# A change to a kernel

A Trainium2 kernel in raw Bass. Each change is traced through the code before it is run; then its result is given, and at the end why.

## The inputs

From the reference program:

~~~python
D_MODEL = 1024
BATCH = 1
SEQ = 512
DEPTH = 2
GRID_W = 64
CTX_LEN = 256
EPS = 1e-6
N_MIXERS = 3
POOL_SLOT, ATTN_SLOT, SGU_SLOT = 0, 1, 2
N_POOL_LAYERS = len(range(POOL_SLOT, DEPTH, N_MIXERS))
N_ATTN_LAYERS = len(range(ATTN_SLOT, DEPTH, N_MIXERS))
N_SGU_LAYERS = len(range(SGU_SLOT, DEPTH, N_MIXERS))
CTX_LAST_READER = max([i for i in range(DEPTH) if i % N_MIXERS == ATTN_SLOT], default=-1)
POOL_WINDOWS = (2, 4, 8, 16)
POOL_GROUPS = len(POOL_WINDOWS)
POOL_CH = D_MODEL // POOL_GROUPS
HEAD_DIM = 64
N_Q_HEADS = D_MODEL // HEAD_DIM
N_KV_HEADS = 4
Q_PER_KV = N_Q_HEADS // N_KV_HEADS
Q_DIM = N_Q_HEADS * HEAD_DIM
KV_DIM = N_KV_HEADS * HEAD_DIM
QKV_DIM = Q_DIM + 2 * KV_DIM
ROPE_THETA = 10000.0
ROPE_AXIS_DIM = HEAD_DIM // 2
Q_BLOCK = 128
CHUNK = 128
SGU_WIDTH = D_MODEL
SGU_CH = 128
SGU_GROUPS = SGU_WIDTH // SGU_CH
N_EXPERT_GROUPS = 4
EXPERTS_PER_GROUP = 4
N_EXPERTS = N_EXPERT_GROUPS * EXPERTS_PER_GROUP
TOPK_IN_GROUP = 2
D_EXPERT = 256
def setup_inputs(seed=0):
    out = dict(first_inputs(seed))
    for name, value in second_inputs(seed + 1).items():
        if name != "x":
            out[name + "_2"] = value
    return out
def setup_inputs(seed=0):
    import zlib
    import numpy as np
    out = dict(_drawn_inputs(seed))
    spreads = {}
    factors = {'norm1_g': 4.539,
     'pool_ls': 3.415,
     'attn_qg': 8.0,
     'attn_kg': 8.0,
     'moe_brg': 20.754,
     'moe_bre': 37.401,
     'norm2_g': 6.733,
     'pool_b': 3.188,
     'ffn_conv_b_2': 20.933,
     'norm_gains_2': 4.614}
    for name, (base, spread) in spreads.items():
        noise = np.random.default_rng([zlib.crc32(name.encode()), seed]).standard_normal(out[name].shape)
        drawn = base * np.exp(spread * noise) if base else spread * noise
        out[name] = __import__('jax').numpy.asarray(drawn.astype(out[name].dtype))
    for name, factor in factors.items():
        out[name] = (out[name] * factor).astype(out[name].dtype)
    return out
~~~

## The kernel

This version passes the check below. Parts that the changes do not touch are left out, as marked.

~~~python
import numpy as np
import concourse.bass as bass
from concourse import mybir
F32 = mybir.dt.float32
BF16 = mybir.dt.bfloat16
I32 = mybir.dt.int32
U32 = mybir.dt.uint32
ALU = mybir.AluOpType
ACT = mybir.ActivationFunctionType
AX = mybir.AxisListType
NB0, NB1 = 27, 23
EPS = 1e-6
# ... lines 13 to 16 left out
CST = {}
def _lay(table, names):
    at = 0
    for name, n in names:
        table[name] = (at, n)
        at += n
# ... lines 23 to 29 stand in the diff
    class Mark:
        def __init__(self, sem, key, val):
            self.sem, self.key, self.val = sem, key, val
    class Engine:
        def __init__(self, eng, name):
            self.eng, self.name, self.sem, self.n, self.seen = eng, name, nc.alloc_semaphore("s_" + name), 0, {}
        def w(self, *marks):
            for m in marks:
                if m is not None and self.seen.get(m.key, 0) < m.val:
                    self.eng.wait_ge(m.sem, m.val)
                    self.seen[m.key] = m.val
            return self
        def d(self, ins):
            ins.then_inc(self.sem, 1)
            self.n += 1
            return Mark(self.sem, self.name, self.n)
        def last(self):
            return Mark(self.sem, self.name, self.n)
    class Dma:
        def __init__(self, name):
            self.sem, self.name, self.n = nc.alloc_semaphore("d_" + name), "d_" + name, 0
        def d(self, ins):
            ins.then_inc(self.sem, 16)
            self.n += 16
            return Mark(self.sem, self.name, self.n)
        def next(self):
            self.n += 16
            return Mark(self.sem, self.name, self.n)
# ... lines 58 to 60 left out
    T, V, S, G, Y = nc.tensor, nc.vector, nc.scalar, nc.gpsimd, nc.sync
    def join(*extra):
        marks = [e.last() for e in (pe, dve, act, pool)]
        for e in (pe, dve, act, pool):
            e.w(*[m for m in marks if m.val], *extra)
    def sb(name, n, dt=F32):
        return nc.alloc_sbuf_tensor(name, [128, n], dt)
    cst, vec = sb("cst", NCST), sb("vec", NVEC)
    XL, XC = nc.alloc_sbuf_tensor("XL", [128, 8, 512], F32), nc.alloc_sbuf_tensor("XC", [128, 8, 256], F32)
    HB = sb("HB", 6400)
    ring = sb("ring", CELL * CELLS)
# ... lines 72 to 79 stand in the diff
        return cst[:, CST[name][0]:CST[name][0] + CST[name][1]]
    def VC(name, i=0, n=None):
        a, m = VEC[name]
        return vec[:, a + i:a + i + (m - i if n is None else n)]
    def W(off, *shape):
        n = 1
        for s in shape:
            n *= s
        assert off + n <= NW, (off, shape)
        v = work[:, off:off + n]
        names = "abcd"[:len(shape)]
        if len(shape) > 1:
            v = v.rearrange("p (%s) -> p %s" % (" ".join(names), " ".join(names)),
                            **{c: s for c, s in zip(names[1:], shape[1:])})
        return v
    def view(base, off, *shape):
        n = 1
        for s in shape:
            n *= s
        v = base[:, off:off + n]
        names = "abcd"[:len(shape)]
        if len(shape) > 1:
            v = v.rearrange("p (%s) -> p %s" % (" ".join(names), " ".join(names)),
                            **{c: s for c, s in zip(names[1:], shape[1:])})
        return v
    cell_free = [[] for _ in range(CELLS)]
    cell_sem = [Dma(f"ring{i}") for i in range(CELLS)]
    sp_list = []
    ring_at = [0]
    class Unit:
        def __init__(self, src, n, reg=None):
            k = -(-n // CELL)
            at = ring_at[0]
            if k == 3:
                at += -at % 3
            if at % CELLS + k > CELLS:
                at += CELLS - at % CELLS
            self.c, self.k = at % CELLS, k
            ring_at[0] = at + k
            waits = [m for i in range(self.c, self.c + k) for m in cell_free[i]]
            for i in range(self.c, self.c + k):
                cell_free[i] = None
            self.ap = ring[:, self.c * CELL:self.c * CELL + n]
            self.m = cell_sem[self.c].next()
            sp_list.append((waits, self.ap, src, cell_sem[self.c].sem, reg))
        def v(self, *shape):
            return view(ring, self.c * CELL, *shape)
        def free(self, *marks):
            for i in range(self.c, self.c + self.k):
                cell_free[i] = list(marks)
    bank = [[] for _ in range(8)]
    def mm(out, l, r, start, stop):
        return T.matmul(out, l, r, start=start, stop=stop, skip_group_check=True)
# ... lines 133 to 176 stand in the diff
                                                 in0=mod[:, layer, 24 * k + 8:24 * k + 16, s], scalar=1.0,
                                                 in1=VC(g, layer * 8, 8), op0=ALU.add, op1=ALU.mult))
        if layer == 0:
            for s in range(2):
# ... lines 181 to 224 stand in the diff
        PT = W(3200, 8, 768)
        prev = None
        for g in range(4):
            h = 1 << g
            src = PH[:, 2 * g:2 * g + 2, :]
# ... lines 230 to 235 stand in the diff
                m = dve.w(m).d(V.tensor_tensor(dst[:, :, 0:n - d], src[:, :, 0:n - d], src[:, :, d:n], ALU.add))
                n -= d
                src = dst
            dve.w(m)
            for s, (a, o, L) in enumerate(((8, 0, 512), (536, 512, 256))):
                m = dve.d(V.scalar_tensor_tensor(
                    out=PT[:, 2 * g:2 * g + 2, o:o + L], in0=src[:, :, a - h:a - h + L], scalar=0.5 / h,
                    in1=x[:, :, a:a + L], op0=ALU.mult, op1=ALU.subtract))
                E = C("edge")[:, g * 16:g * 16 + 16]
                for at, t, k in ((0, 0, h), (8, L - h + 1, h - 1)):
# ... lines 246 to 248 left out
                    m1 = dve.d(V.tensor_tensor(tmp, src[:, :, a - h + t:a - h + t + k],
                                               E[:, at:at + k].unsqueeze(1).to_broadcast([128, 2, k]), ALU.mult))
                    m = dve.w(m, m1).d(V.tensor_tensor(PT[:, 2 * g:2 * g + 2, o + t:o + t + k], tmp,
                                                       x[:, :, a + t:a + t + k], ALU.subtract))
            pe.w(m, u.m)
            for mo in range(2):
                c = 2 * g + mo
                for s, (o, L, X) in enumerate(((0, 512, XL), (512, 256, XC))):
# ... lines 257 to 261 left out
                    mp = pe.d(i)
                    y = W(9600 + (s * 2 + c % 2) * 512, L)
                    ma = act.w(mp, prev).d(S.activation(y, PS[:, b, 0:L], ACT.Identity,
# ... lines 265 to 273 stand in the diff
    d_xs = [Dma(f"xs_{i}") for i in range(3)]
    d_ys = [Dma(f"ys_{i}") for i in range(2)]
    d_ga = [Dma(f"ga{i}") for i in range(4)]
    blk = nc.alloc_sbuf_tensor("blk", [128, 32], I32)
    slot = nc.alloc_sbuf_tensor("slot", [128, 2, 6], I32)
    gate = nc.alloc_sbuf_tensor("gate", [128, 2, 6], F32)
    zero_mark = []
    def clear_slots(after):
        z = W(NW - 1024, 1024)
        m = dve.w(*after).d(V.memset(z, 0.0))
        act.w(m)
        zero_mark.append(d_xs0.d(S.dma_start(XS.rearrange("(b p) n -> p b n", p=128),
                                             z.unsqueeze(1).to_broadcast([128, NB0, 1024]))))
# ... lines 287 to 294 stand in the diff
        segs = ((0, 512, 4), (512, 256, 5))[:len(streams)]
        wr = VC("wr", layer * 160, 160).rearrange("p (k e) -> p k e", e=20)
# ... lines 297 to 302 stand in the diff
                                            ALU.add))
            bank[b] = [ml]
        for t in range(nt):
            if t == 1:
                pe.w(ml, *bank[6])
                for q in range(nt):
                    i = T.transpose(PS[:, 6, q * 20:q * 20 + 20], lt[0:20, q * 128:(q + 1) * 128], ident[0:20, 0:20])
                m_l = pe.d(i)
            for hf in range(2):
                b = (2 * t + hf) % 4
                pe.w(*bank[b])
                for i in range(4):
                    q = T.transpose(PS[:, b, i * 128:(i + 1) * 128], H[:, hf * 4 + i, t * 128:(t + 1) * 128], ident)
                m = pe.d(q)
                mt.append(act.w(m).d(S.activation(htok[:, t, hf * 512:(hf + 1) * 512], PS[:, b, :], ACT.Copy)))
                bank[b] = [mt[-1]]
        at = [6912]
        def new(*shape):
            n = 1
            for s in shape:
                n *= s
            v = W(at[0], *shape)
            at[0] += n
            return v
        def bc(x, axis, shape):
            return x.unsqueeze(axis).to_broadcast([128, *shape])
        L = new(nt, 20)
        chain = [dve.w(m_l).d(V.tensor_copy(L, PS[:, 6, 0:nt * 20].rearrange("p (t e) -> p t e", e=20)))]
        bank[6] = [chain[0]]
# ... lines 332 to 335 left out
        def first_max(x, val, onehot):
# ... lines 337 to 339 left out
            mx = new(nt)
# ... lines 341 to 354 left out
        step(V.scalar_tensor_tensor(out=e2, in0=O1, scalar=-3e38, in1=ein, op0=ALU.mult, op1=ALU.add))
# ... lines 356 to 387 left out
        step(V.tensor_scalar(base, base, 128.0, None, ALU.mult))
        pos, xx, sl = new(nt, 16), new(nt, 16), new(nt)
        step(V.tensor_tensor(pos, PS[:, 4, 0:nt * 16].rearrange("p (t e) -> p t e", e=16), bc(base, 1, (nt, 16)),
                             ALU.add))
        bank[4] = bank[5] = [chain[0]]
        for i, Si in enumerate((S1, S2)):
            step(V.tensor_tensor(xx, Si.rearrange("p t g e -> p t (g e)"), pos, ALU.mult))
            step(V.tensor_reduce(sl, xx, AX.X, ALU.add))
# ... lines 396 to 398 left out
        step(V.tensor_tensor(cmpb, bc(end, 1, (NB, 16)), C("iota")[:, 0:NB].unsqueeze(2).to_broadcast([128, NB, 16]),
                             ALU.is_le))
        step(V.tensor_reduce(be, cmpb, AX.X, ALU.add))
        step(V.tensor_scalar(be, be, 15.0, 16.0 * layer, ALU.min, ALU.add))
        step(V.tensor_copy(blk[:, 0:NB], be))
        m_blk = chain[0]
        pool.w(*mt, m_slot, *zero_mark, *(xs_done))
        sc_marks = []
        for t in range(nt):
            for i in range(2):
                dd_ = d_sc[2 * t + i]
                sc_marks.append(dd_.d(G.indirect_dma_start(
                    XS[:, :], bass.IndirectOffsetOnAxis(slot[:, i, t:t + 1].bitcast(U32), 0), htok[:, t, :], None)))
        if filler is not None:
            filler()
        o = 9216
        xs = [W(o + i * 1024, 1024) for i in range(3)]
# ... lines 416 to 425 stand in the diff
        def load(b):
            q = d_xs[b % 3]
            m = q.next()
            sp_list.append(([*sc_marks, xs_use.get(b - 3)], xs[b % 3], XS[b * 128:(b + 1) * 128, :], q.sem, None))
            xs_m[b] = m
            units[b] = Unit(A["wexp"], 6144, reg=(blk, b, m_blk))
        def turn(b):
            mks = []
            for hf in range(2):
                k = hf
                pe.w(xs_m[b], *bank[k])
                for i in range(4):
                    q = T.transpose(PS[:, k, i * 128:(i + 1) * 128], xs[b % 3][:, (hf * 4 + i) * 128:(hf * 4 + i + 1) * 128],
                                    ident)
# ... lines 440 to 449 left out
        def up(b):
# ... lines 451 to 457 left out
            m1 = act.w(m, hd_m.get(b - 2)).d(S.activation(sg[b % 2], PS[:, k, 0:256], ACT.Silu))
            hd_m[b] = dve.w(m1, m).d(V.tensor_tensor(hd[b % 2], sg[b % 2], PS[:, k, 256:512], ALU.mult))
            bank[k] = [hd_m[b]]
        def down(b):
# ... lines 462 to 470 left out
            ms = []
            for hf in range(2):
                k = 6 + hf
                pe.w(*bank[k])
                for c in range(2):
                    i = mm(PS[:, k, :], hT[b % 2][:, c, :], w[:, c, hf * 512:(hf + 1) * 512], c == 0, c == 1)
# ... lines 477 to 480 left out
                else:
                    mk = act.w(m, y_use.get(b - 2)).d(S.activation(dst, PS[:, k, :], ACT.Copy))
                bank[k] = [mk]
                ms.append(mk)
            u.free(m)
            q = d_ys[b % 2]
            act.w(*ms)
            y_use[b] = q.d(S.dma_start(YS[b * 128:(b + 1) * 128, :], yb[b % 2]))
        for b in range(min(2, NB)):
            load(b)
        turn(0)
        for b in range(NB):
            up(b)
            if b:
# ... lines 495 to 497 left out
            if b + 1 < NB:
                turn(b + 1)
        down(NB - 1)
        xs_done.clear()
        xs_done.extend(xs_m.values())
        join(y_use[NB - 1], y_use[NB - 2])
        ytok = W(0, 6, 1024)
        gb = [W(6144 + i * 1024, 1024) for i in range(4)]
        use = [None, None]
        tm = []
        for t in range(nt):
            gm = []
            pool.w(use[t % 2])
            for i in range(2):
                n = 2 * (t % 2) + i
                gm.append(d_ga[n].d(G.indirect_dma_start(
                    gb[n], None, YS[:, :], bass.IndirectOffsetOnAxis(slot[:, i, t:t + 1].bitcast(U32), 0))))
            n = 2 * (t % 2)
            m = dve.w(gm[0]).d(V.tensor_scalar(ytok[:, t, :], gb[n], gate[:, 0, t:t + 1], None, ALU.mult))
            use[t % 2] = dve.w(gm[1], m).d(V.scalar_tensor_tensor(
                out=ytok[:, t, :], in0=gb[n + 1], scalar=gate[:, 1, t:t + 1], in1=ytok[:, t, :],
                op0=ALU.mult, op1=ALU.add))
            tm.append(use[t % 2])
        for c in range(8):
            for s in streams:
                X, ts_ = ((XL, range(4)), (XC, range(4, 6)))[s]
                b = (c % 2) * 2 + s
                pe.w(*bank[b], *[tm[t] for t in ts_])
                for i, t in enumerate(ts_):
                    q = T.transpose(PS[:, b, i * 128:(i + 1) * 128], ytok[:, t, c * 128:(c + 1) * 128], ident)
                m = pe.d(q)
                n = len(ts_) * 128
# ... lines 530 to 536 stand in the diff
        Tb = [[W(o + 1536 + (2 * i + h) * 768, 6, 128) for h in range(2)] for i in range(2)]
        st = W(o + 1536 + 3072, 2, 2, 3)
        p_use, t_use, pm, tmk = [None, None], {}, {}, {}
        rot = [0]
        def chain(u, h):
# ... lines 542 to 545 left out
            P = Pb[h]
            if bias is not None:
                b1, b2 = bias(p, t, h)
                dve.w(m, p_use[h]).d(V.tensor_tensor(P[:, 0:512], s3[:, 0:512], b1, ALU.add))
                m = dve.d(V.tensor_tensor(P[:, 512:768], s3[:, 512:768], b2, ALU.add))
                bank[2 * h] = bank[2 * h + 1] = [m]
                s3 = P
            m1 = dve.w(m).d(V.tensor_reduce(x[:, 0:1], s3, AX.X, ALU.max, negate=True))
            m2 = act.w(m1, p_use[h]).d(S.activation(P, s3, ACT.Exp, bias=x[:, 0:1], accum_out=x[:, 1:2]))
# ... lines 555 to 592 left out
        for u in range(N):
# ... lines 594 to 596 left out
            turn(u, 1)
            if u + 1 < N:
                chain(u + 1, 1)
# ... lines 600 to 607 stand in the diff
        rope = W(8704, 2, 512)
        m_rope = d_rope.d(S.dma_start(rope, A["rope"]))
        o = 9728
        sq = [W(o + i * 512, 512) for i in range(2)]
# ... lines 612 to 615 left out
        mz = dve.d(V.memset(K, 0.0))
        mq = dve.d(V.tensor_scalar(qs, VC("qg"), 0.125, None, ALU.mult))
        count = [0]
        hold = {}
        def head_norm(m, b, n, g, with_rope, outs):
# ... lines 621 to 623 left out
            m1 = act.w(m, h.get("sq")).d(S.activation(sq[i][:, 0:n], PS[:, b, 0:n], ACT.Square))
            pe.w(m1, *bank[2 + i])
            m2 = pe.d(mm(PS[:, 2 + i, 0:n], C("blk"), sq[i][:, 0:n], True, True))
# ... lines 627 to 640 left out
            m6 = pe.d(mm(PS[:, 4 + i, :], C("rot"), kn[i], True, True))
            m7 = dve.w(m5, m_rope).d(V.tensor_tensor(t1[i], kn[i], rope[:, 0, :], ALU.mult))
            m8 = dve.w(m6, m7).d(V.tensor_tensor(kn[i], PS[:, 4 + i, :], rope[:, 1, :], ALU.mult))
            bank[4 + i] = [m8]
            dve.w(m8, mz)
            for ap, pr in outs:
                m9 = dve.d(V.tensor_tensor(ap, t1[i][pr, :], kn[i][pr, :], ALU.add))
            hold[i] = {"sq": m2, "rr": m5, "kn": m9}
            return m9
        u = Unit(A["wkv"], 4096)
        w = u.v(8, 512)
        pe.w(u.m)
        for c in range(2):
# ... lines 654 to 659 stand in the diff
                mk = head_norm(m, s, n, VC("kg"), s == 0, [(K[pr, h, a:a + n], pr) for pr, h in halves])
        for t in range(6):
            b = 6 + t % 2
            pe.w(*bank[b])
            for k in range(8):
                i = mm(PS[:, b, 0:256], HT[:, k, t * 128:(t + 1) * 128], w[:, k, 256:512], k == 0, k == 7)
            m = pe.d(i)
            mv = act.w(m).d(S.activation(Vt[:, t, :], PS[:, b, 0:256], ACT.Copy))
            bank[b] = [mv]
        u.free(m)
        for n in range(2):
            u = Unit(A["wq"][n], 4096)
# ... lines 672 to 692 left out
        def finish(p, m):
            return act.w(m).d(S.activation(OT[:, p, :], PS[:, 6, :], ACT.Copy))
        softmax_units([(p, t) for p in range(8) for t in range(4)], scores, None, values, 9728, finish)
        join()
        for n in range(2):
            u = Unit(A["wo"][n], 4096)
            w = u.v(8, 512)
            pe.w(u.m)
            for j in range(4):
# ... lines 702 to 704 left out
                    i = mm(PS[:, b, :], w[:, k, j * 128:(j + 1) * 128], OT[:, k, :], k == 0, k == 7)
                m = pe.d(i)
# ... lines 707 to 716 stand in the diff
            if len(o.shape) == 3:
                x = x.rearrange("p (l r) -> p r l", r=4)
# ... lines 719 to 741 stand in the diff
            u = Unit(A[name][n] if per == 2 else A[name], 4096)
            w = u.v(kc, 4096 // kc)
            pe.w(u.m)
            for j in range(8 // per):
                c, b = 8 // per * n + j, j % 2
                pe.w(*bank[b])
# ... lines 748 to 764 stand in the diff
        for n in range(2):
            u = Unit(A["sbv"][n], 4096)
            w = u.v(8, 512)
            pe.w(u.m)
            for t in range(4):
# ... lines 770 to 775 stand in the diff
            u.free(m)
        mV = act.last()
        unit = [None]
        qk_m, qk_use, a_m, tz_use, sp_use = {}, {}, {}, {}, {}
        def qk(j):
            if j % 2 == 0:
                unit[0] = Unit(A["sbqk"][j // 2], 4096)
# ... lines 783 to 787 left out
            for k in range(8):
                i = mm(PS[:, 6, :], w[:, k, o:o + 128], HL[:, k, :], k == 0, k == 7)
# ... lines 790 to 796 left out
            ms = [mq]
# ... lines 798 to 804 left out
        def head(j, h):
            b0 = 3 * h
# ... lines 807 to 818 left out
            m1 = act.w(m, tz_use.get(h)).d(S.activation(t, z, ACT.Abs))
            m1 = act.w(m1).d(S.activation(t, t, ACT.Exp, scale=-1.0))
            m1 = act.w(m1).d(S.activation(t, t, ACT.Ln, bias=1.0))
            m2 = dve.w(m1, sp_use.get(h)).d(V.scalar_tensor_tensor(out=s_, in0=z, scalar=0.0, in1=t, op0=ALU.max,
# ... lines 823 to 827 left out
        def sums(j, h):
            b0 = 3 * h
# ... lines 830 to 845 left out
            m1 = act.w(m).d(S.activation(t, z, ACT.Exp))
# ... lines 847 to 849 left out
        def pv(j):
            pe.w(mV, *a_m[0], *a_m[1], *bank[7])
            o = [PS[64 * h:64 * h + 64, 7, :] for h in range(2)]
            def v(n, h):
                return Vt[:, n, (2 * j + h) * 64:(2 * j + h) * 64 + 64]
# ... lines 855 to 857 left out
            for n, a, c, L in ((0, 512, 128, 384), (1, 1024, 256, 256), (2, 896, 384, 128)):
                for h in range(2):
                    i = mm(o[h][:, c:c + L], v(n, h), Tz[h][:, a:a + L], False, n == 2)
            m = pe.d(i)
            tz_use[0] = tz_use[1] = m
            bank[7] = [act.w(m).d(S.activation(OT[:, j, :], PS[:, 7, :], ACT.Copy))]
# ... lines 864 to 872 left out
        join()
        project_out("sbo", 8, OT)
        add_normed(0, 1, False)
    d_tab, d_raw = Dma("tab"), Dma("raw")
    def dilated():
        normed(1, 0, lambda c: HL[:, c, :].rearrange("p (r l) -> p r l", r=4))
        oh = W(0, 2304)
        tb = W(2304, 3, 1792)
        rel = W(2304 + 5376, 24)
        m1 = d_tab.d(S.dma_start(oh[0:33, :], A["onehot"]))
        m2 = d_tab.d(S.dma_start(rel[0:33, :], A["rel"]))
        pe.w(m2)
        b = 0
        at = 0
        ms = []
        for g, n in ((0, 1792), (1, 256), (2, 256)):
            for c in range(0, n, 512):
# ... lines 890 to 892 left out
                ms.append(act.w(m).d(S.activation(tb[0:8, g, c:c + L], PS[0:8, b, 0:L], ACT.Copy)))
                bank[b] = [ms[-1]]
                at += L
                b += 1
        TAB = A["tab"]
        act.w(ms[-1])
# ... lines 899 to 901 left out
            at += n
        join(m_tab)
# ... lines 904 to 911 stand in the diff
        for g in range(3):
            u = Unit(A["dilv"][g], 4096)
            w = u.v(8, 512)
            pe.w(u.m)
            for t in range(4):
# ... lines 917 to 922 stand in the diff
            u.free(m)
        unit = [None]
        raw_use = [None]
        for j in range(4):
            for g in range(3):
                n = 3 * j + g
                if n % 2 == 0:
                    unit[0] = Unit(A["dilqk"][n // 2], 4096)
# ... lines 931 to 948 left out
            for h in range(2):
                src = bass.AP(TAB.tensor, (2 * j + h) * 2304, [[1, 128], [256, 9], [1, 128]])
# ... lines 951 to 968 left out
            def bias(p, t, h):
# ... lines 970 to 974 left out
            def finish(p, m):
                return act.w(m).d(S.activation(OT[:, p, :], PS[:, 6, :], ACT.Copy))
            softmax_units([(j, t) for t in range(4)], scores, bias, values, o, finish)
            join()
        project_out("dilo", 4, OT)
        add_normed(1, 1, True)
    def ffn(i):
        normed(i, 2, lambda c: HL[:, c, :])
        F = W(0, 22, 512)
        gu = [[W(11264 + (2 * k + s) * 512, 512) for s in range(2)] for k in range(2)]
        use = {}
        for n in range(11):
            u = Unit(A["ffnu"][i, n], 4096)
            w = u.v(8, 512)
            pe.w(u.m)
            for jj in range(2):
                j = 2 * n + jj
                ms = []
                for s in range(2):
                    b = (2 * j + s) % 4
                    ch = 22 * s + j
# ... lines 996 to 1001 stand in the diff
                    def cw(tap):
                        return VC("convw", (i * 3 + tap) * 44 + ch, 1)
                    m = act.w(mp, use.get(j - 2)).d(S.activation(y, PS[:, b, :], ACT.Identity, scale=cw(2),
                                                                 bias=VC("convb", i * 44 + ch, 1)))
                    for tap in (1, 0):
                        d = 2 - tap
                        m = dve.w(m, mp).d(V.scalar_tensor_tensor(
                            out=y[:, d:512], in0=PS[:, b, 0:512 - d], scalar=cw(tap), in1=y[:, d:512],
                            op0=ALU.mult, op1=ALU.add))
                    bank[b] = [m]
                    ms.append(m)
                g, uu = gu[j % 2]
                m = act.w(ms[0]).d(S.activation(g, g, ACT.Silu))
                use[j] = dve.w(m, ms[1]).d(V.tensor_tensor(F[:, j, :], g, uu, ALU.mult))
            u.free(mp)
        join()
        for c in range(8):
            u = Unit(A["ffnd"][i, c], 2816)
            w = u.v(22, 128)
            b = 4 + c % 2
            pe.w(u.m, *bank[b])
            for k in range(22):
# ... lines 1024 to 1037 stand in the diff
    ffn(0)
    dilated()
    ffn(1)
    d_out = Dma("out")
    m = d_out.d(S.dma_start(A["out"].rearrange("(c p) n -> p c n", p=128), XL[:, :, :]))
    act.w(m)
    for waits, dst, src, sem, reg in sp_list:
        sp.w(*waits)
        if reg is not None:
            table, b, mk = reg
            sp.w(mk)
            r = Y.value_load(table[0:1, b:b + 1], min_val=0, max_val=31)
            src = src[bass.ds(r, 1), :, :].rearrange("a p n -> (a p) n")
        Y.dma_start(dst, src).then_inc(sem, 16)
def _cols(v):
    return np.ascontiguousarray(np.asarray(v).reshape(-1, 128).T)
def _tiles(w, n):
    K, N = w.shape
    return np.ascontiguousarray(w.reshape(K // 128, 128, N // n, n).transpose(2, 1, 0, 3).reshape(N // n, 128, -1))
def _constants():
    f = np.float32
    p = np.arange(128)
    c = np.zeros((128, NCST), f)
    def put(name, v):
        a, n = CST[name]
# ... lines 1063 to 1068 stand in the diff
    put("nones", -1.0)
    put("tris", p[:, None] < p[None, :])
    put("flip", p[:, None] == 127 - p[None, :])
    rot = np.zeros((128, 128), f)
# ... lines 1073 to 1077 left out
    put("rot", rot)
    put("sbm", p[:, None] < p[None, :])
    put("desc", np.arange(4, 0, -1)[None, :])
    put("iota", np.arange(32)[None, :])
    put("one16", 1.0)
# ... lines 1083 to 1091 left out
    rows, gw = 8, 64
    row, col = np.repeat(np.arange(rows), gw), np.tile(np.arange(gw), rows)
# ... lines 1094 to 1119 left out
def kernel(**inputs):
    import concourse.bacc as _bacc
    from concourse.bass_utils import run_bass_kernel_spmd as _run
    I = {k: np.asarray(v) for k, v in inputs.items()}
    cst, rope, onehot = _constants()
    vec = np.zeros((128, NVEC), np.float32)
    def put(name, v, rows=128):
        a, n = VEC[name]
        vec[0:rows, a:a + n] = v
    cc = np.stack([I["c"][0], I["c_ctx"]], -1)
# ... lines 1130 to 1135 left out
    put("qg", np.tile(I["attn_qg"][0], 2)[:, None])
    put("kg", np.tile(I["attn_kg"][0], 2)[:, None])
# ... lines 1138 to 1159 left out
        "wmod": np.stack([_tiles(I["w_mod"][i], 512) for i in range(2)]),
# ... lines 1161 to 1172 left out
    A = {k: nc.dram_tensor("in_" + k, list(v.shape), F32, kind="ExternalInput").ap() for k, v in arrays.items()}
    A["out"] = nc.dram_tensor("out_x", [1024, 512], F32, kind="ExternalOutput").ap()
    A["xs"] = nc.dram_tensor("xs", [NB0 * 128, 1024], F32, kind="Internal").ap()
    A["ys"] = nc.dram_tensor("ys", [NB0 * 128, 1024], F32, kind="Internal").ap()
    A["tab"] = nc.dram_tensor("tab", [8, 2304], F32, kind="Internal").ap()
# ... lines 1178 to 1180 left out
~~~

## The check

Each version is built for the chip and then run in the instruction-level simulator with its race detector on. The run must end, and the outputs must be finite and agree with the reference within bounds. A version can fail by a data race, a semaphore race, a deadlock, NaN or inf, wrong values, a read of memory that it has not written, or a refusal by the build. The simulator fills memory that was never written with NaN and refuses most reads of bytes that still belong to an earlier tile. The race detector takes semaphore waits and drains, with what follows from them, as order. Queue order serves between TensorE's matmuls and transposes, except in the row-tile case below; on another engine it does not order a compute instruction's write after an earlier compute instruction's read, whatever the distance. It also counts as data races, when nothing orders them, two engines on one PSUM bank and 32-partition quadrant, reads included; two matmuls from different row tiles of one tiling mode into one bank and quadrant; and two Pool instructions in which different Q7 cores both read or both write the same 16 partitions, the cores being counted from each operand's start partition. A wait on an engine's compute instruction covers its earlier compute instructions. Most reads of SBUF or PSUM bytes last written under another tensor's name are refused, padding included.

## Change 1, to the kernel above

~~~diff
--- before.py
+++ after.py
@@ -23,7 +23,7 @@
     return at
 NVEC = _lay(VEC, [("cc", 16), ("bmod", 96), ("n1g", 16), ("n2g", 16), ("poolb", 8), ("poolls", 8),
                   ("qg", 1), ("kg", 1), ("ng", 64), ("convw", 264), ("convb", 88), ("wr", 320), ("br", 2)])
-NCST = _lay(CST, [("ident", 128), ("mean", 128), ("ones", 128), ("blk", 128), ("ntri", 128), ("nones", 128),
+NCST = _lay(CST, [("ident", 128), ("mean", 32), ("sel", 512), ("ones", 128), ("blk", 128), ("ntri", 128), ("nones", 128),
                   ("tris", 128), ("flip", 128), ("rot", 128), ("sbm", 128), ("desc", 4), ("iota", 32),
                   ("one16", 16), ("edge", 64), ("eps", 1)])
 def build(nc, A):
@@ -72,8 +72,11 @@
     mod = nc.alloc_sbuf_tensor("mod", [128, 2, 48, 2], F32)
     aff = nc.alloc_sbuf_tensor("aff", [128, 2, 2, 8, 2], F32)
     plv = nc.alloc_sbuf_tensor("plv", [128, 2, 8, 2], F32)
-    sc = nc.alloc_sbuf_tensor("sc", [128, 8, 2], F32)
-    NW = 17600
+    sc = nc.alloc_sbuf_tensor("sc", [128, 8, 32], F32)
+    adrow = nc.alloc_sbuf_tensor("adrow", [128, 2, 128], F32)
+    sq = nc.alloc_sbuf_tensor("sq", [128, 4, 512], F32)
+    rs = nc.alloc_sbuf_tensor("rs", [128, 2, 128], F32)
+    NW = 15384
     work = sb("work", NW)
     PS = nc.alloc_psum_tensor("PS", [128, 8, 512], F32)
     def C(name):
@@ -133,44 +136,43 @@
     d_c, d_v, d_x, d_xc = Dma("c"), Dma("v"), Dma("x"), Dma("xc")
     m_v = d_v.d(S.dma_start(vec[:, :], A["vec"]))
     m_c = d_c.d(S.dma_start(cst[:, :], A["cst"]))
-    m_x = d_x.d(S.dma_start(XL[:, :, :], A["xT"].rearrange("(c p) n -> p c n", p=128)))
-    m_xc = d_xc.d(S.dma_start(XC[:, :, :], A["ctxT"].rearrange("(c p) n -> p c n", p=128)))
-    m_sc = act.w(m_v).d(S.activation(sc[:, :, :], VC("cc").rearrange("p (k s) -> p k s", s=2), ACT.Silu))
+    m_sc = dve.d(V.memset(sc[:, :, :], 0.0))
+    m_sc = act.w(m_v, m_sc).d(S.activation(sc[:, :, 0:2], VC("cc").rearrange("p (k s) -> p k s", s=2), ACT.Silu))
     for e in (pe, dve, act, pool):
         e.w(m_c, m_v)
+    xm, hm = [[[] for _ in range(8)] for _ in range(2)], [[] for _ in range(8)]
+    def load_x():
+        for X, src, q, s in ((XL, "xT", d_x, 0), (XC, "ctxT", d_xc, 1)):
+            m = q.next()
+            sp_list.append(([], X[:, :, :], A[src].rearrange("(c p) n -> p c n", p=128), q.sem, None))
+            for c in range(8):
+                xm[s][c] = [m]
     ident = C("ident")
     identb = sb("identb", 128, BF16)
     negm = sb("negm", 512, BF16)
     dve.d(V.tensor_copy(identb[:, :], ident))
     for n in range(4):
         dve.d(V.tensor_scalar(negm[:, n * 128:(n + 1) * 128], C("sbm"), -1.0, -NEG, ALU.add, ALU.mult))
-    adrow = sb("adrow", 1024)
-    def adaln(layer, b0, b1, bt):
-        rows = [None, None]
-        last = None
-        for n in range(12):
-            u = Unit(A["wmod"][layer, n], 4096)
-            w = u.v(8, 512)
-            b = (b0, b1)[n % 2]
-            pe.w(u.m, m_sc, *bank[b])
-            for k in range(8):
-                i = mm(PS[0:2, b, :], sc[:, k, :], w[:, k, :], k == 0, k == 7)
-            m = pe.d(i)
-            u.free(m)
-            row = adrow[0:2, (n % 2) * 512:(n % 2) * 512 + 512]
-            m2 = act.w(m, rows[n % 2]).d(S.activation(row, PS[0:2, b, :], ACT.Copy))
-            bank[b] = [m2]
-            pe.w(m2, *(bank[bt] if n == 0 else []))
-            for i in range(4):
-                c = (n * 4 + i) * 2
-                q = T.transpose(PS[:, bt, c:c + 2], row[:, i * 128:(i + 1) * 128], ident[0:2, 0:2])
-            last = rows[n % 2] = pe.d(q)
-        pm = PS[:, bt, 0:96].rearrange("p (n s) -> p n s", s=2)
-        for s in range(2):
-            m = dve.w(last).d(V.tensor_tensor(mod[:, layer, :, s], pm[:, :, s],
-                                              VC("bmod", layer * 48, 48), ALU.add))
-        bank[bt] = [m]
-        dve.w(m)
+    row_use = [None, None]
+    row_n = [0]
+    def adaln_step(layer, n, b):
+        u = Unit(A["wmod"][layer, n], 4096)
+        w = u.v(8, 512)
+        r = row_n[0] % 2
+        row_n[0] += 1
+        pe.w(u.m, m_sc, *bank[b])
+        for k in range(8):
+            for j in range(4):
+                i = mm(PS[32 * j:32 * j + 32, b, 0:128], sc[:, k, :], w[:, k, j * 128:(j + 1) * 128], k == 0, k == 7)
+        m = pe.d(i)
+        u.free(m)
+        m = act.w(m, row_use[r]).d(S.activation(adrow[:, r, :], PS[:, b, 0:128], ACT.Copy))
+        m = row_use[r] = pe.w(m).d(T.transpose(PS[:, b, 128:256], adrow[:, r, :], ident))
+        cols = PS[:, b, 128:256].rearrange("p (j s) -> p j s", s=32)[:, :, 0:2]
+        bias = VC("bmod", layer * 48 + 4 * n, 4).unsqueeze(2).to_broadcast([128, 4, 2])
+        bank[b] = [dve.w(m).d(V.tensor_tensor(mod[:, layer, 4 * n:4 * n + 4, :], cols, bias, ALU.add))]
+        dve.w(bank[b][0])
+    def adaln_end(layer):
         for k, g in ((0, "n1g"), (1, "n2g")):
             for s in range(2):
                 m = dve.d(V.scalar_tensor_tensor(out=aff[:, layer, k, :, s],
@@ -181,44 +183,61 @@
                 m = dve.d(V.tensor_tensor(plv[:, 0, :, s], mod[:, 0, 16:24, s], VC("poolls"), ALU.mult))
             for s in range(2):
                 m = dve.w(m).d(V.tensor_tensor(plv[:, 1, :, s], plv[:, 0, :, s], VC("poolb"), ALU.mult))
-        return m
-    def rstd(src, n, off, b, ready):
-        R = W(off, n)
-        sq = [W(off + n, n), W(off + 2 * n, n)]
-        used = [None, None]
+        for e in (dve, act):
+            e.w(m)
+    sq_use, rs_use, sq_n = [None] * 4, [None, None], [0]
+    def rstd(src, n, s, ready):
+        G = n // 128
         for c in range(8):
-            m = act.w(used[c % 2], *ready).d(S.activation(sq[c % 2], src(c), ACT.Square))
-            pe.w(m, *(bank[b] if c == 0 else []))
-            used[c % 2] = pe.d(mm(PS[:, b, 0:n], C("mean"), sq[c % 2], c == 0, c == 7))
-        m = act.w(used[1]).d(S.activation(R, PS[:, b, 0:n], ACT.Sqrt, bias=C("eps")))
-        bank[b] = [m]
-        return R, dve.w(m).d(V.reciprocal(R, R))
-    def modulated(layer, k, out, streams, ready):
-        ms = []
-        off = 0
-        rs = []
+            i = sq_n[0] % 4
+            sq_n[0] += 1
+            q = sq[:, i, 0:n]
+            if c % 2:
+                m = dve.w(sq_use[i], *ready[c]).d(V.tensor_tensor(q, src(c), src(c), ALU.mult))
+            else:
+                m = act.w(sq_use[i], *ready[c]).d(S.activation(q, src(c), ACT.Square))
+            pe.w(m, *(bank[s] if c == 0 else []))
+            for j in range(G):
+                x = mm(PS[32 * j:32 * j + 32, s, 0:128], C("mean"), q[:, j * 128:(j + 1) * 128], c == 0, c == 7)
+            sq_use[i] = pe.d(x)
+        r = rs[0:32 * G, s, :]
+        m = act.w(sq_use[i], rs_use[s]).d(S.activation(r, PS[0:32 * G, s, 0:128], ACT.Sqrt, bias=C("eps")[0:32 * G, :]))
+        bank[s] = [m]
+        m = dve.w(m).d(V.reciprocal(r, r))
+        pe.w(m, *bank[2 + s])
+        for j in range(G):
+            x = mm(PS[:, 2 + s, j * 128:(j + 1) * 128], C("sel")[0:32 * G, j * 128:(j + 1) * 128], r, True, True)
+        rs_use[s] = pe.d(x)
+        return PS[:, 2 + s, 0:n], rs_use[s]
+    def stats(s):
+        X, n = ((XL, 512), (XC, 256))[s]
+        return rstd(lambda c: X[:, c, :], n, s, xm[s])
+    def modulated(layer, k, out, streams, rs_=None):
+        if rs_ is None:
+            rs_ = {s: stats(s) for s in streams}
+        marks = {}
+        dve.w(pe.last(), act.last(), dve.last())
         for s in streams:
-            X, n = ((XL, 512), (XC, 256))[s]
-            rs.append((s, X, n, *rstd(lambda c, X=X: X[:, c, :], n, off, s, ready)))
-            off += 3 * n
-        for s, X, n, R, m in rs:
+            X = (XL, XC)[s]
+            R, m = rs_[s]
+            marks[s] = []
             for c in range(8):
                 o = out(c, s)
-                m1 = dve.w(m, *ready).d(V.scalar_tensor_tensor(
+                m1 = dve.w(m).d(V.scalar_tensor_tensor(
                     out=o, in0=X[:, c, :], scalar=aff[:, layer, k, c, s:s + 1], in1=R,
                     op0=ALU.mult, op1=ALU.mult))
-                m2 = act.w(m1).d(S.activation(o, o, ACT.Identity, bias=mod[:, layer, 24 * k + c, s:s + 1]))
-            ms.append(m2)
-        return ms
+                marks[s].append(act.w(m1).d(S.activation(o, o, ACT.Identity,
+                                                         bias=mod[:, layer, 24 * k + c, s:s + 1])))
+            bank[2 + s] = [m1]
+        return marks
     HT = HB[:, 0:6144].rearrange("p (c n) -> p c n", n=768)
     HL = HB[:, 0:4096].rearrange("p (c n) -> p c n", n=512)
-    def pool_mixer():
+    def pool_mixer(rs_, filler):
         PH = HB[:, :].rearrange("p (c n) -> p c n", n=800)
         pads = [PH[:, :, 0:8], PH[:, :, 520:536], PH[:, :, 792:800]]
         for a in pads:
             mz = dve.d(V.memset(a, 0.0))
-        mh = modulated(0, 0, lambda c, s: PH[:, c, 8:520] if s == 0 else PH[:, c, 536:792], (0, 1), [m_x, m_xc, dve.last()])
-        join()
+        mh = modulated(0, 0, lambda c, s: PH[:, c, 8:520] if s == 0 else PH[:, c, 536:792], (0, 1), rs_)
         u = Unit(A["poolw"], 2048)
         w = u.v(4, 2, 256)
         Sa, Sb = W(0, 2, 800), W(1600, 2, 800)
@@ -230,6 +249,7 @@
             x = src
             n = 800
             m = None
+            dve.w(mz, *[mh[s][c] for s in range(2) for c in (2 * g, 2 * g + 1)])
             for st in range(g + 1):
                 d = 1 << st
                 dst = (Sa, Sb)[st % 2]
@@ -265,9 +285,10 @@
                                                         scale=plv[:, 0, c, s:s + 1], bias=plv[:, 1, c, s:s + 1]))
                     bank[b] = [ma]
                     mx = dve.w(ma).d(V.tensor_tensor(X[:, c, :], X[:, c, :], y, ALU.add))
+                    xm[s][c] = [mx]
                 prev = mx
+            filler(g)
         u.free(pe.last())
-        join()
     XS, YS = A["xs"], A["ys"]
     d_xs0 = Dma("xs0")
     d_sc = [Dma(f"sc{i}") for i in range(12)]
@@ -287,8 +308,7 @@
     def moe(layer, nt, NB, filler):
         streams = (0, 1) if nt == 6 else (0,)
         H = HT if nt == 6 else HL
-        modulated(layer, 1, lambda c, s: H[:, c, 0:512] if s == 0 else H[:, c, 512:768], streams, [])
-        join()
+        mh = modulated(layer, 1, lambda c, s: H[:, c, 0:512] if s == 0 else H[:, c, 512:768], streams)
         htok = W(0, 6, 1024)
         mt = []
         lt = W(6144, 768)
@@ -297,6 +317,7 @@
         for o, n, b in segs:
             pe.w(*bank[b])
             for k in range(8):
+                pe.w(mh[b - 4][k])
                 i = mm(PS[0:20, b, 0:n], wr[:, k, :], H[:, k, o:o + n], k == 0, k == 7)
             m = pe.d(i)
             ml = dve.w(m).d(V.tensor_scalar(lt[0:20, o:o + n], PS[0:20, b, 0:n], VC("br", layer, 1)[0:20, :], None,
@@ -416,10 +437,9 @@
         o += 3072
         xT = [W(o + i * 1024, 8, 128) for i in range(2)]
         o += 2048
-        sg = [W(o + i * 256, 256) for i in range(2)]
-        hd = [W(o + 512 + i * 256, 256) for i in range(2)]
-        hT = [W(o + 1024 + i * 256, 2, 128) for i in range(2)]
-        o += 1536
+        sg = [sq[:, i, 0:256] for i in range(2)]
+        hd = [sq[:, i, 256:512] for i in range(2)]
+        hT = [W(o + i * 256, 2, 128) for i in range(2)]
         yb = [W(6144, 1024), W(7168, 1024)]
         xs_m, xs_use, xT_m, xT_use = {}, {}, {}, {}
         units, hd_m, y_use = {}, {}, {}
@@ -530,7 +550,7 @@
                 bank[b] = [dve.w(m).d(V.scalar_tensor_tensor(
                     out=X[:, c, :], in0=PS[:, b, 0:n], scalar=mod[:, layer, 40 + c, s:s + 1], in1=X[:, c, :],
                     op0=ALU.mult, op1=ALU.add))]
-        join()
+                xm[s][c] = bank[b]
     xs_done = []
     def softmax_units(units_, scores, bias, values, o, finish):
         Pb = [W(o + i * 768, 768) for i in range(2)]
@@ -600,8 +620,7 @@
             pv(u)
     d_rope = Dma("rope")
     def attention():
-        mh = modulated(1, 0, lambda c, s: HT[:, c, 0:512] if s == 0 else HT[:, c, 512:768], (0, 1), [])
-        join()
+        mh = modulated(1, 0, lambda c, s: HT[:, c, 0:512] if s == 0 else HT[:, c, 512:768], (0, 1))
         Q = W(0, 8, 512)
         K = W(4096, 4, 768)
         Vt = W(7168, 6, 256)
@@ -654,6 +673,7 @@
             for s, (a, n) in enumerate(((0, 512), (512, 256))):
                 pe.w(*bank[s])
                 for k in range(8):
+                    pe.w(mh[s][k])
                     i = mm(PS[:, s, 0:n], w[:, k, c * 128:(c + 1) * 128], HT[:, k, a:a + n], k == 0, k == 7)
                 m = pe.d(i)
                 halves = [(slice(0, 64), 2 * c), (slice(64, 128), 2 * c + 1)]
@@ -707,10 +727,11 @@
                 bank[b] = [dve.w(m).d(V.scalar_tensor_tensor(
                     out=XL[:, c, :], in0=PS[:, b, :], scalar=mod[:, 1, 16 + c, 0:1], in1=XL[:, c, :],
                     op0=ALU.mult, op1=ALU.add))]
+                xm[0][c] = bank[b]
             u.free(m)
-        join()
     def normed(i, n, out):
-        R, m = rstd(lambda c: XL[:, c, :], 512, 0, 0, [])
+        R, m = stats(0)
+        dve.w(pe.last(), act.last(), dve.last())
         for c in range(8):
             x, r = XL[:, c, :], R
             o = out(c)
@@ -719,23 +740,26 @@
                 r = R.rearrange("p (l r) -> p r l", r=4)
             m = dve.w(m).d(V.scalar_tensor_tensor(out=o, in0=x, scalar=VC("ng", (i * 4 + n) * 8 + c, 1), in1=r,
                                                   op0=ALU.mult, op1=ALU.mult))
-        join()
+            hm[c] = [m]
+        bank[2] = [m]
+    an_use = [None, None]
     def add_normed(i, n, permuted):
-        R, m = rstd(lambda c: HL[:, c, :], 512, 0, 0, [])
-        t = [W(1536 + k * 512, 512) for k in range(2)]
-        use = [None, None]
+        R, m = rstd(lambda c: HL[:, c, :], 512, 0, hm)
         for c in range(8):
-            m1 = dve.w(m, use[c % 2]).d(V.scalar_tensor_tensor(
-                out=t[c % 2], in0=HL[:, c, :], scalar=VC("ng", (i * 4 + n) * 8 + c, 1), in1=R,
+            t = sq[:, c % 2, :]
+            dve.w(m, an_use[c % 2], sq_use[c % 2])
+            m1 = dve.d(V.scalar_tensor_tensor(
+                out=t, in0=HL[:, c, :], scalar=VC("ng", (i * 4 + n) * 8 + c, 1), in1=R,
                 op0=ALU.mult, op1=ALU.mult))
-            y = t[c % 2]
+            y = t
             if permuted:
                 y = y.rearrange("p (r l) -> p l r", r=4)
                 x = XL[:, c, :].rearrange("p (l r) -> p l r", r=4)
             else:
                 x = XL[:, c, :]
-            use[c % 2] = dve.w(m1).d(V.tensor_tensor(x, x, y, ALU.add))
-        join()
+            xm[0][c] = [dve.w(m1).d(V.tensor_tensor(x, x, y, ALU.add))]
+            an_use[c % 2] = sq_use[c % 2] = xm[0][c][0]
+        bank[2] = [m1]
     def project_out(name, kc, src):
         per = 1 if kc == 4 else 2
         for n in range(per):
@@ -748,17 +772,16 @@
                 for k in range(kc):
                     i = mm(PS[:, b, :], w[:, k, j * 128:(j + 1) * 128], src[:, k, :], k == 0, k == kc - 1)
                 m = pe.d(i)
-                bank[b] = [act.w(m).d(S.activation(HL[:, c, :], PS[:, b, :], ACT.Copy))]
+                hm[c] = bank[b] = [act.w(m).d(S.activation(HL[:, c, :], PS[:, b, :], ACT.Copy))]
             u.free(m)
-        join()
     def stick():
         normed(0, 0, lambda c: HL[:, c, :])
         Vt = W(0, 4, 1024)
         OT = W(4096, 8, 512)
-        q2 = [W(8192 + i * 512, 512) for i in range(2)]
-        k2 = [[W(9216 + (2 * i + h) * 512, 512) for h in range(2)] for i in range(2)]
-        Tz = [W(11264 + h * 1280, 1280) for h in range(2)]
-        Sp = [W(13824 + h * 1280, 1280) for h in range(2)]
+        q2 = [XC[:, 2 * i:2 * i + 2, :].rearrange("p a n -> p (a n)") for i in range(2)]
+        k2 = [[W(8192 + (2 * i + h) * 512, 512) for h in range(2)] for i in range(2)]
+        Tz = [W(10240 + h * 1280, 1280) for h in range(2)]
+        Sp = [W(12800 + h * 1280, 1280) for h in range(2)]
         for i in range(2):
             for h in range(2):
                 mz = dve.d(V.memset(k2[i][h], 0.0))
@@ -770,6 +793,7 @@
                 b = 6 + t % 2
                 pe.w(*bank[b])
                 for k in range(8):
+                    pe.w(*hm[k])
                     i = mm(PS[:, b, :], HL[:, k, t * 128:(t + 1) * 128], w[:, k, :], k == 0, k == 7)
                 m = pe.d(i)
                 bank[b] = [act.w(m).d(S.activation(Vt[:, t, n * 512:(n + 1) * 512], PS[:, b, :], ACT.Copy))]
@@ -904,8 +928,8 @@
         Vt = W(0, 3, 4, 512)
         q3 = W(6144, 3, 512)
         k3 = W(7680, 3, 2, 512)
-        raw = W(10752, 9, 128)
-        o = 11904
+        raw = view(sq[:, :, :].rearrange("p a n -> p (a n)"), 0, 9, 128)
+        o = 10752
         OT = XC[:, :, :].rearrange("p a n -> p (a n)").rearrange("p (a n) -> p a n", n=512)
         Z = HB[:, 4096:6400].rearrange("p (h s l) -> p h s l", h=2, l=128)
         mz = dve.d(V.memset(k3, 0.0))
@@ -917,6 +941,7 @@
                 b = 6 + t % 2
                 pe.w(*bank[b])
                 for k in range(8):
+                    pe.w(*hm[k])
                     i = mm(PS[:, b, :], HL[:, k, t * 128:(t + 1) * 128], w[:, k, :], k == 0, k == 7)
                 m = pe.d(i)
                 bank[b] = [act.w(m).d(S.activation(Vt[:, g, t, :], PS[:, b, :], ACT.Copy))]
@@ -996,6 +1021,7 @@
                     y = gu[j % 2][s]
                     pe.w(*bank[b])
                     for k in range(8):
+                        pe.w(*hm[k])
                         q = mm(PS[:, b, :], w[:, k, jj * 256 + s * 128:jj * 256 + s * 128 + 128], HL[:, k, :],
                                k == 0, k == 7)
                     mp = pe.d(q)
@@ -1024,14 +1050,27 @@
                 q = mm(PS[:, b, :], w[:, k, :], F[:, k, :], k == 0, k == 21)
             m = pe.d(q)
             u.free(m)
-            bank[b] = [act.w(m).d(S.activation(HL[:, c, :], PS[:, b, :], ACT.Copy))]
-        join()
+            hm[c] = bank[b] = [act.w(m).d(S.activation(HL[:, c, :], PS[:, b, :], ACT.Copy))]
         add_normed(i, 3, False)
-    adaln(0, 6, 7, 5)
-    join()
+    for n in range(4):
+        adaln_step(0, n, 6 + n % 2)
+    load_x()
+    for n in range(4, 9):
+        adaln_step(0, n, 6 + n % 2)
+    rs_ = {s: stats(s) for s in range(2)}
+    for n in range(9, 12):
+        adaln_step(0, n, 6 + n % 2)
+    adaln_end(0)
     clear_slots([])
-    pool_mixer()
-    moe(0, 6, NB0, lambda: adaln(1, 1, 2, 3))
+    def early(g):
+        for n in (2 * g, 2 * g + 1):
+            adaln_step(1, n, 6 + n % 2)
+    def late():
+        for n in range(8, 12):
+            adaln_step(1, n, 7)
+        adaln_end(1)
+    pool_mixer(rs_, early)
+    moe(0, 6, NB0, late)
     attention()
     moe(1, 4, NB1, None)
     stick()
@@ -1063,6 +1102,7 @@
         c[:, a:a + n] = v
     put("ident", np.eye(128))
     put("mean", 1.0 / 1024)
+    put("sel", np.concatenate([(p[:, None] == 32 * j) * np.ones((1, 128)) for j in range(4)], -1))
     put("ones", 1.0)
     put("blk", (p[:, None] // 64 == p[None, :] // 64) / 64.0)
     put("ntri", -1.0 * (p[:, None] >= p[None, :]))
~~~

### Trace

**Step 1. Hunks in order.**
- Constants: `mean` shrinks to 32 columns, `sel` (512) is new.
- Buffers: `sc` grows to 32 columns; `adrow` is [128,2,128]; `sq`, `rs` are new; `NW` falls to 15384.
- Prologue: X loads move to `sp_list`; marks `xm`, `hm` appear. `adaln` becomes `adaln_step` (four column tiles and a transpose in bank b) plus `adaln_end`.
- `rstd`/`stats`: squares in `sq`, sums in bank s, broadcast in bank 2+s. `modulated` returns marks per chunk.
- `pool_mixer`: takes `rs_` and a filler, loses two joins.
- `moe`: loses two joins, waits on `mh`, puts `sg`, `hd` in `sq`, sets `xm`.
- `attention`, `normed`, `add_normed`, `project_out`, `ffn`: lose their joins around the norms; `add_normed` uses `sq`.
- `stick`: q2 moves to XC. `dilated`: `raw` moves to `sq`, `o` is 10752.
- Main sequence: adaln steps are spread out. `_constants` fills `sel`.

**Step 2. Space.** Is there room? In floats: work 15384, XL 4096, XC 2048, HB 6400, vec 900, cst 128+32+512+1024+117=1813, mod/aff/plv 288, sc/adrow/rs 768, sq 2048, small tables about 376, together 34121. Usable space is about 53248 floats. 6144 floats make a k=3 unit, which suggests CELL 2048; `CELLS` is left out, and nine cells (18432) give 52553, or 210212 of about 212,800 bytes. W extents fit: softmax ends at 10752+1536+3072+12=15372, Sp at 15360, hT at 14848.

**Step 3. Ring, with poolw held across `filler(g)`.** A held cell is `None`, and iterating it would stop the build. With nine cells the twelve first units start at 0,2,4,6,9,11,13,15,18,20,22,24, leaving 26. poolw takes 26, cell 8. The eight filler units start at 27,29,31,33,36,38,40,42, cells 0,2,4,6 twice; at 35 the test `at % CELLS + k > CELLS` skips cell 8. No clash under nine cells; the constant itself is unseen.

**Step 4. `adaln_step`.** n=0: outputs `PS[32*j:32*j+32, 6, 0:128]`, M=32, K=128, at legal column tiles 0/32/64/96. Does each j's start clear another's bits? The Trainium skill's PSUM page puts the zero region at bank × quadrant, and each j has its own quadrant. All 128 rows are written since `sc` is zeroed first and act waits that memset. act copies, pe waits it, transposes to columns 128:256, dve reads columns 32j+s, and `bank[b]` takes the dve mark. n=8 and n=11 follow with `row_use` guarding `adrow`. Only one tensor input comes from PSUM. Sound.

**Step 5. `rstd`.** s=0, c=0: act squares to sq[0] after xm; pe waits. c=1: dve to sq[1]; c=4 reuses sq[0] after `sq_use[0]`; c=7 uses sq[3]. r has 32G rows; `sel[0:32G]` picks row 32j, so the broadcast is correct for G=4 and G=2 (K=64). `rs_use` guards r, `bank[2+s]` guards the result bank. In `modulated` each dve instruction reads one PSUM input.

**Step 6. Pool without joins.** Is PH read before act shifts it? `dve.w(mz, *[mh[s][c] ...])` covers both streams and chunks 2g, 2g+1. XL writes follow those same waits, hence follow the dve reads. The next HB write follows `dve.w(pe.last(), act.last(), dve.last())`. Its `z` at 14360 overlaps hT, but the scatter waits `zero_mark` and xs loads wait `sc_marks`, so hT comes later.

**Step 7. moe and attention.** `pe.w(mh[b - 4][k])` precedes each H read. sg over sq: act waits pe's later matmul, which covers the squares' readers; the remaining `join(y_use...)` covers the way back. The X combine sets `xm`, read by the next stats. Rope's DMA over gb is issued by act after it waited dve marks later than the gb reads. `wo` sets `xm[0][c]`. Closed.

**Step 8. stick, dilated, ffn interior.** q2 in XC comes after moe(1)'s join. `raw` in sq comes after `join(m_tab)`, and a join stands before the next rstd. Projections wait `hm[k]`. The onehot matmuls start at bank 0 and reach bank 2, which dve reads as R in `normed`; whether `*bank[b]` is awaited lies in lines left out, so nothing is concluded there.

**Step 9. `add_normed`, last instance.** In ffn(1), `add_normed(1, 3, False)`: act squares even chunks and takes Sqrt after `act.w(sq_use[i], rs_use[s])`. Then dve reciprocal, pe broadcast, then for c=0..7 dve writes t and `xm[0][c] = [dve.w(m1).d(V.tensor_tensor(x, x, y, ALU.add))]`, where x is `XL[:, c, :]`. The ending `join()` is removed. Who orders later readers? For c=0 through 7, only those who wait `xm`, or a dve mark past it. Inside the sequence, stats(0) waits `*ready[c]` with `xm[0]`.

**Step 10. The reader with no stats in front.** After `ffn(1)` stand the unchanged lines `d_out = Dma("out")` and `m = d_out.d(S.dma_start(A["out"]..., XL[:, :, :]))`. Is there a wait between? The trailing `act.w(m)` waits the DMA itself, after issue. The last act instruction is the Sqrt, which waited only a pe mark from the mean sums. At that point dve has not begun its reciprocal, and the eight XL adds depend on that Sqrt. So act may issue the DMA straight behind it, with no wait on any `xm[0][c]`. Formerly the closing `join()` in `add_normed` made act wait dve's last instruction. That wait has no replacement: the DMA reads XL unordered with all eight dve writes. The DMA page has any semaphore wait made on the issuing sequencer before dispatch, and none is there.

**Step 11. Weighing.** The unordered XL read is present on every schedule, since the final chain sqrt, reciprocal, broadcast and sixteen dve instructions lies between the DMA's issue and the data. Stale values would also reach the output, but the race detector reports the missing order first. The dilated bank question would be another race if its lines lack a wait. The forecast is a data race on XL between the output DMA and the last `add_normed`.

Verdict before the run: it fails with a data race (chance of passing: 4 in 100).

### Result

The version failed with a data race.

~~~text
RaceCondition: Single-core race (core 0)
WRITE(XL) without proper synchronization with prior op READ(XL) that updates d_out to 16, but this WRITE only waited on d_out >= 0. The prior op is SDMA packets on HWDGE queue of Activation (qActDynamicHW) engines 0,1,2,3,4,5,6,7,8,9,10,11,12,13,14,15 (#67 on engine 0).
Prior Instruction I-13059 : ACT DMACopy out=[dt.float32@out_x_set:[[512, 128], [65536, 8], [1, 512]]] in=[dt.float32@XL_set:[[4096, 128], [512, 8], [1, 512]]] queue=qActDynamicHW mode=Copy oob_is_err=True cce_op=AluOpType.bypass single_packet=False ant_dge_precooked=True  update:S[d_out]+=16
Current Instruction I-13037 : DVE TensorTensor wait:S[s_dve]>=1460 out=[dt.float32@XL_set:[[4096, 128], [1, 512]]] in=[dt.float32@XL_set:[[4096, 128], [1, 512]], dt.float32@sq_set:[[2048, 128], [1, 512]]] op=AluOpType.add  update:S[s_dve]++1
~~~

## Trying a fix

Step 10 found it: the prior READ(XL) is ACT DMACopy I-13059 into out_x_set, and the current WRITE(XL) is DVE TensorTensor I-13037, an add of the last `add_normed`. The repair must make act wait `xm[0][7]`, which covers all eight adds, before issuing the DMA.

~~~diff
--- before.py
+++ after.py
@@ -1079,4 +1079,5 @@
     ffn(1)
     d_out = Dma("out")
+    act.w(*xm[0][7])
     m = d_out.d(S.dma_start(A["out"].rearrange("(c p) n -> p c n", p=128), XL[:, :, :]))
     act.w(m)
~~~

The last `add_normed` sets `xm[0][7]` to the mark of its final dve add. Waiting on that count covers the seven earlier adds, and act issues the output DMA only afterwards. No dve instruction depends on act past that point, so no deadlock arises, and no space is added. The reported race lies at the end of the program, so most earlier orderings have likely passed; wrong values are the remaining risk. Chance of passing: 88 in 100.

The patched version passed the check.

The run confirms that `act.w(*xm[0][7])` cures the fault: one wait on the last add covers the seven before it. The check passed; the patched version was not run on a chip. All norm changes stay. The output is still sent by one DMA of all eight chunks, as before the change, so that DMA needs all eight adds. After the last `add_normed` it is the only reader of XL, and the code shows no further place to mend.

## Why change 1 failed

The deciding rule is in the code and in the Trainium skill's page on DMA: a semaphore wait happens on the issuing sequencer before dispatch, and act had none on the adds. Before the change, the `join()` that closed `add_normed` made act wait for dve's last instruction. A chip would be harmed too, because stale XL could be sent out (not run).

The trace in hindsight. The forecast was right, and step 10 decided it. The recount of step 2 gives 34121 floats without the ring and, with nine cells, 210212 bytes. The doubt in step 8 about the onehot matmuls and bank 2 rested on lines left out; the patched version keeps those lines as they were and passed, so the check finds no race there. The nine cells in steps 2 and 3 were a guess from the printed sizes; the pass is consistent with it and does not show it.

To carry over. When a closing `join()` is removed and replaced by per-chunk marks, look at every later reader and writer of the buffer, the output DMA included, and check that its issuing engine waits on those marks or on something that follows from them.
